# A change to a kernel

A Trainium2 kernel in raw Bass. Each change is traced through the code before it is run; then its result is given, and at the end why.

## The inputs

From the reference program:

~~~python
D_MODEL = 1024
BATCH = 1
SEQ = 1024
DEPTH = 1
DEC_BATCH = 8
DEC_SEQ = 1
PAST_LEN = 8192
PAGE_SIZE = 128
D_MIX = D_MODEL
D_HGRN = D_MIX // 2
D_S5 = D_MIX - D_HGRN
HGRN_HEAD_DIM = 128
HGRN_HEADS = D_HGRN // HGRN_HEAD_DIM
HGRN_CHUNK = 64
S5_GROUP_CH = 16
S5_GROUPS = D_S5 // S5_GROUP_CH
S5_STATE = 64
D_FF = ((8 * D_MODEL // 3 + 127) // 128) * 128
CONV_W = 3
D_IN_PROJ = 4 * D_HGRN + D_S5
ALPHA = (2 * DEPTH) ** 0.25
BETA = (8 * DEPTH) ** -0.25
LN_EPS = 1e-5
RMS_EPS = 1e-6
F_FLOOR = 1e-20
kernel_name = "hymba_hgrn2_s5_convffn_deepnorm_step"
~~~

The reference program's inputs, by name, type and shape:

~~~text
x_prompt: float32 [1, 1024, 1024]
x_sample: float32 [8, 1, 1024]
state_hgrn: float32 [1, 8, 4, 128, 128]
state_s5_re: float32 [1, 8, 32, 64]
state_s5_im: float32 [1, 8, 32, 64]
cache_ffn_conv: float32 [1, 8, 2, 5632]
w_in: float32 [1, 1024, 2560]
hgrn_lb_logits: float32 [1, 512]
hgrn_norm_g: float32 [1, 128]
s5_lambda_re: float32 [1, 32, 64]
s5_lambda_im: float32 [1, 32, 64]
s5_log_dt: float32 [1, 32]
s5_b_re: float32 [1, 32, 64, 16]
s5_b_im: float32 [1, 32, 64, 16]
s5_c_re: float32 [1, 32, 16, 64]
s5_c_im: float32 [1, 32, 16, 64]
s5_d: float32 [1, 512]
w_glu: float32 [1, 512, 512]
w_out: float32 [1, 1024, 1024]
ln1_g: float32 [1, 1024]
ln1_b: float32 [1, 1024]
w_ffn_up: float32 [1, 1024, 5632]
ffn_conv_w: float32 [1, 3, 5632]
ffn_conv_b: float32 [1, 5632]
w_ffn_down: float32 [1, 2816, 1024]
ln2_g: float32 [1, 1024]
ln2_b: float32 [1, 1024]
~~~

## The kernel

This version passes the check below. Parts that the changes do not touch are left out, as marked.

~~~python
import concourse.bass as bass
from concourse import mybir
from contextlib import ExitStack
F32 = mybir.dt.float32
F32R = mybir.dt.float32r
ALU = mybir.AluOpType
ACT = mybir.ActivationFunctionType
P = 128
D = 1024
KD = D // P
TP = 1024
NS = 8
T = TP + NS
NB = 3
CW = T // NB
# ... lines 16 to 18 left out
FF = 2816
JT = FF // P
G = 32
GC = G // HEADS
PR = GC // 2
SS = 64
L = 8
NL = TP // L
UC = NS + NL + NS
HC = NS + 1 + NL
ALPHA = 2.0 ** 0.25
# ... lines 30 to 37 stand in the diff
INV_TWO_PI = 0.15915494309189535
ROUND = 12582912.0
PI_SAFE = 3.1415925
U_N, F_N, GLU_N, OUT_N, FFN_N = 0, 4, 16, 20, 22
# ... lines 42 to 44 left out
HELD = 2 * NB
ACT_LEVEL = 6
LAST_BANKS = [3 * m + b for m, b in LAST[:HELD]]
# ... lines 48 to 53 left out
DIRECT = (14, 15)
# ... lines 55 to 83 left out
        last = len(rows_of(n)) - 1
# ... lines 85 to 108 left out
        elif step in ("a+", "b+"):
# ... lines 110 to 114 left out
        elif step in ("kt", "kv", "o"):
            o.append((step, h - 1))
        elif step in ("f0", "f1", "f2"):
# ... lines 118 to 153 left out
        elif step in ("zh", "zl"):
# ... lines 155 to 179 left out
        for step, slot in zip(S5_STEPS, S5_SLOTS[c]):
# ... lines 181 to 235 left out
        elif s[0] in parts:
# ... lines 237 to 241 left out
    return i % 6 if i else 6 + AHEAD_BANK
# ... lines 243 to 262 stand in the diff
        return [("tile", j, s) for s in range(2)] if j < PLAIN else [("combo", j, x) for x in PREPARED]
    return [(kind, j, m) for m in range(KD)]
JOBS = [w for st in STAGES[1:] for w in weights_of(st)]
HI_COUNT = {w: i + 1 for i, w in enumerate(JOBS)}
LO_COUNT = {w: i + 1 for kinds in (("combo",), ("tile", "down", "last")) for i, w in enumerate(w for w in JOBS if w[0] in kinds)}
SUM_COUNT = {("combo", j, x): len(SUMS) * (j - PLAIN) + i + 1 for j in range(PLAIN, JT) for i, x in enumerate(SUMS)}
def group_count(j, name):
    return len(GROUPS) * (j - PLAIN) + [g for g, _ in GROUPS].index(name) + 1
def piece_count(j, name):
    return len(PIECES) * (j - PLAIN) + PIECES.index(name) + 1
def mix_count(j, name):
    return len(MIXES) * (j - PLAIN) + MIXES.index(name) + 1
def part_of(j):
    return max(q for q, (j0, _) in enumerate(PARTS) if j0 <= j)
# ... lines 277 to 286 left out
LOAD = load_numbers()
# ... lines 288 to 294 stand in the diff
def slot_users():
    before, user = {}, {}
# ... lines 297 to 305 left out
class Lane:
    def __init__(self, eng, own):
        self.eng, self.own, self.count, self.last = eng, own, {}, None
    def __call__(self, ins, event=None, by=1):
# ... lines 310 to 313 left out
        sem = self.own if event is None else event
        ins.then_inc(sem, by)
        key = id(sem)
        self.count[key] = self.count.get(key, 0) + by
        self.last = (sem, self.count[key])
# ... lines 319 to 323 left out
def layer(nc, xT, w_units, w_v, w_glu, w_out, w_up, w_dn, s5q, s5p, dskip, lbl, normg, lnp, convp, s0, cache_old,
          yT, hp, s5st, cache_new, hs, cache_row0):
    ctx = ExitStack()
    with ctx:
        def sb(name, shape, dt=F32, c=ctx):
            return c.enter_context(nc.sbuf_tensor(name, shape, dt))
        def sem(name):
            return ctx.enter_context(nc.semaphore(name))
        XH, XL = sb("XH", [P, KD, T], F32R), sb("XL", [P, KD, T], F32R)
        raw = [sb(f"raw{i}", [P, KD * P]) for i in range(2)]
        wh = [sb(f"wh{i}", [P, KD * P], F32R) for i in range(2)]
        p0 = ExitStack()
        WS = [sb(f"WS{i}", [P, KD * P], F32, p0) for i in range(2)]
# ... lines 337 to 344 left out
        psum = ctx.enter_context(nc.psum_tensor("psum", [P, 8, 512], F32))
# ... lines 346 to 357 left out
        E = sb("E", [P, 2, PR, NL], F32, pa)
# ... lines 359 to 380 left out
        FZ, Q, SG, K, QP, DP, SC = ([even[x], odd[x]] for x in ("FZ", "Q", "SG", "K", "QP", "DP", "SC"))
# ... lines 382 to 394 left out
        TR = sb("TR", [P, KD, T], F32R, p2)
        p2.close()
        R = sb("R", [P, KD, T])
# ... lines 398 to 401 left out
        WOL = [sb(f"WOL{m}", [P, KD * P], F32R, p2) for m in range(2, KD)]
# ... lines 403 to 409 stand in the diff
        p2.close()
# ... lines 411 to 417 stand in the diff
        yscr = nc.dram_tensor("yscr", [HEADS, P, GC * (NS + NL)], F32).ap()
# ... lines 419 to 421 left out
        def sems(names):
            return (sem(x) for x in names.split())
        def two(name):
            return [sem(f"{name}{i}") for i in range(2)]
# ... lines 426 to 450 left out
        acc1, mean1, xc1, sq1, sq1_low, sq_high = sems("acc1 mean1 xc1 sq1 sq1_low sq_high")
# ... lines 452 to 455 left out
        cp_in, cache_out = two("cp_in"), two("cache_out")
        halo, u_full, h0_ready, conv_done, silu_done = sems("halo u_full h0_ready conv_done silu_done")
        a_ready, a_hi, a_lo, row0_out = sems("a_ready a_hi a_lo row0_out")
# ... lines 459 to 465 stand in the diff
        block = ctx.enter_context(nc.Block())
        def banks(slot):
            return psum[:, 3 * slot:3 * slot + 3, 0:CW]
# ... lines 469 to 485 left out
        def blk(b):
            return slice(CW * b, CW * b + CW)
# ... lines 488 to 493 left out
        def half(buf, slot):
            return buf[slot // 2][:, HW * (slot % 2):HW * (slot % 2) + HW]
        def raw_half(x):
            i = int(x[2]) - 1
            return raw[int(x[1]) - 1][:, HW * i:HW * i + HW]
        def in_raw(n):
            return loaded[n % 2], 16 * (n // 2 + 1)
        def used(w):
            kind, j, x = w
            if kind == "combo":
                return group_done, group_count(j, [g for g, c in GROUPS if c == x][-1])
            if kind == "tile":
# ... lines 506 to 533 stand in the diff
            if n < OUT_N:
# ... lines 535 to 539 left out
        def _(sp):
# ... lines 541 to 548 left out
            def store_unit(n):
                sp.wait_ge(*evacuated(n))
                dst = uscr[n] if n < F_N else fscr[n - F_N]
# ... lines 552 to 682 left out
            def weights_in(w):
# ... lines 684 to 686 left out
                if kind == "up":
                    src, width = w_up[2 * j + x], KD * P
                else:
                    j0, nk = PARTS[j]
                    src, width = w_dn[x, :, j0 * P:(j0 + nk) * P], nk * P
# ... lines 692 to 696 left out
            def store_cache(j):
                for s in range(2):
                    sp.wait_ge(*full(j, s))
                    sp.dma_start(cache_new[2 * j + s], ub[s][:, TP:2 + T]).then_inc(cache_out[s], 16)
            def residual_in(q, m):
                if q == 0:
# ... lines 703 to 717 stand in the diff
                sp.dma_start(rscr[m], staged(m)).then_inc(rs_out[STAGE[m]], 16)
# ... lines 719 to 724 left out
            for b0, b1 in ((0, 2), (2, NB)):
                sp.wait_ge(x1_hi, KD * b1)
                for m in range(KD):
                    sp.dma_start(rscr[m][:, CW * b0:CW * b1], R[:, m, CW * b0:CW * b1]).then_inc(r_saved[b0 // 2], 16)
            for (kind, j), before, nxt in zip(STAGES[1:], STAGES, STAGES[2:] + [None]):
                if kind == "up":
                    weights_in((nxt[0], nxt[1], 0))
                    conv_params(j, 0)
                    if before[0] == "up":
                        store_cache(j - 1)
                    weights_in((nxt[0], nxt[1], 1))
# ... lines 736 to 766 stand in the diff
                    for m in range(KD):
                        sp.wait_ge(*stored_down(j - 1, m))
                    sp.wait_ge(group_done, group_count(JT - 1, GROUPS[-1][0]))
                    for m in range(KD):
                        if m >= 4:
                            weights_in(("last", j, m))
                        sp.dma_start(R[:, m, :], rscr[m]).then_inc(row_in[m], 16)
# ... lines 774 to 786 left out
        def _(act):
# ... lines 788 to 965 left out
            def hi(w):
                kind, j, x = w
                for u in BEFORE[w]:
                    if u == ("tile", 0, 0) or u == ("tile", 0, 1):
                        act.wait_ge(mm_done, FFN_N + u[2] + 1)
                    else:
# ... lines 972 to 981 stand in the diff
                    dst, src = wh[2 * j + x][:, :], raw[x][:, :]
                else:
                    act.wait_ge(*in_raw(LOAD[w]))
                    n = PARTS[j][1] * P
                    dst, src = wh[x % 4][:, 0:n], raw[x % 2][:, 0:n]
                act.activation(dst, src, ACT.Copy).then_inc(w_hi, 1)
# ... lines 988 to 1015 left out
            def evacuate_tile(j, s):
# ... lines 1017 to 1026 left out
                act.activation(b3(ub[s][:, 2:2 + T]), banks(s), ACT.Copy).then_inc(u_full, 1)
                act.activation(b3(hb[s][:, :]), banks(s), ACT.Identity, scale=cp[s][:, 2:3], bias=cp[s][:, 3:4]).then_inc(h_full[s], 1)
# ... lines 1029 to 1040 stand in the diff
                act.activation(hb[1][:, :], hb[1][:, :], ACT.Silu).then_inc(silu_done, 1)
            def gated_hi(j):
                q = part_of(j)
# ... lines 1044 to 1054 stand in the diff
                evacuate_tile(0, s)
            for (kind, j), before, nxt in zip(STAGES[1:], STAGES, STAGES[2:] + [None]):
# ... lines 1057 to 1114 stand in the diff
                        act.wait_ge(*stored_down(before[1], 7))
                    tap(j, 1)
                elif kind == "down":
                    silu(before[1])
                    for m in range(4, KD):
                        hi(("down", j, m))
                    for w in todo:
# ... lines 1122 to 1127 stand in the diff
                            gated_hi(JT - 1)
                        act.wait_ge(*in_raw(LOAD["last", j, m]))
                        n = PARTS[j][1] * P
                        act.activation(XH[:, m, 0:n], raw[m % 2][:, 0:n], ACT.Copy).then_inc(w_hi, 1)
            exp_and_ln()
            for s in range(2):
                act.wait_ge(cache_out[s], 16 * JT)
# ... lines 1135 to 1261 left out
        def _(pe):
# ... lines 1263 to 1508 left out
            def three(bank, w, k, xh, xl, start, stop, go_on=False):
                w_h, w_l = w
                for p_, (a, x) in enumerate(((w_h, xh), (w_h, xl), (w_l, xh))):
                    ins = nc.tensor.matmul(psum[:, bank, 0:CW], a[:, k * P:(k + 1) * P], x, start=(start and p_ == 0), stop=(stop and p_ == 2),
                                           skip_group_check=go_on)
                return ins
            def plain_pair(j):
                for s in range(2):
                    pe.wait_ge(*low_done(("tile", j, s)))
                    pe.wait_ge(h_full[s], j)
                    w = wh[2 * j + s], wl[2 * j + s]
                    for k in range(KD):
                        for b in range(NB):
# ... lines 1522 to 1577 stand in the diff
                for m in range(KD):
# ... lines 1579 to 1588 stand in the diff
                        for b in range(NB):
                            last = three(3 * (m % 2) + b, (wh[m % 4], wl[m % 4]), k, AH[:, k, blk(b)], AL[:, k, blk(b)], k == 0, k == nk - 1)
# ... lines 1591 to 1599 left out
            def group(i, ks):
                m, b = LAST[i]
                bank = LAST_BANKS[i % HELD]
# ... lines 1603 to 1610 stand in the diff
            def mean(b):
# ... lines 1612 to 1616 left out
                nc.tensor.matmul(psum[:, 6, 0:CW], ones_ln[:, :], R[:, KD - 1, blk(b)], start=False, stop=True).then_inc(mean2, 1)
            def variance(b):
# ... lines 1619 to 1623 left out
                nc.tensor.matmul(psum[:, 7, 0:CW], ones_ln[:, :], sqacc[:, 1, :], start=False, stop=True).then_inc(var2, 1)
            for i in range(HELD):
                m, b = LAST[i]
# ... lines 1627 to 1641 stand in the diff
                    pe.wait_ge(*low_done(("last", q, m)))
                pe.wait_ge(last_evac, i - HELD + 1)
# ... lines 1644 to 1660 left out
        def _(dve):
# ... lines 1662 to 2027 left out
            def scale_x1(b):
                def low(m):
                    dve.wait_ge(x1_hi, KD * b + m + 1)
                    me(TT(XL[:, m, blk(b)], R[:, m, blk(b)], XH[:, m, blk(b)].bitcast(F32), ALU.subtract), x1_lo)
# ... lines 2032 to 2058 left out
            scale_x1(NB - 1)
            me(dve.memset(ub[0][:, 0:2], 0.0))
# ... lines 2061 to 2088 stand in the diff
                        dve.wait_ge(*in_raw(LOAD["up", j, s]))
                    a, b_, op = raw_half("A11"), raw_half("A21"), ALU.subtract
                elif x == "S2":
                    dve.wait_ge(w_sum, SUM_COUNT["combo", j, "S3"])
                    a, b_, op = raw_half("A22"), s3, ALU.subtract
                elif x == "S1":
                    a, b_, op = raw_half("A21"), raw_half("A22"), ALU.add
                else:
                    dve.wait_ge(w_sum, SUM_COUNT["combo", j, "S2"])
                    a, b_, op = raw_half("A12"), s2, ALU.subtract
# ... lines 2099 to 2111 stand in the diff
                dve.wait_ge(cp_in[s], 16 * (j + 1))
                h_, u_, w = hb[s], ub[s], cp[s]
                STT(h_[:, 0:TP], u_[:, 1:1 + TP], w[:, 1:2], h_[:, 0:TP], ALU.mult, ALU.add)
                STT(h_[:, TP:T], w[:, 12:20], w[:, 1:2], h_[:, TP:T], ALU.mult, ALU.add).then_inc(h0_ready, 1)
                dve.wait_ge(h0_ready, 2 * j + s + 1)
                STT(h_[:, 0:TP], u_[:, 0:TP], w[:, 0:1], h_[:, 0:TP], ALU.mult, ALU.add)
# ... lines 2118 to 2188 stand in the diff
                    for m in range(KD):
                        dve.wait_ge(down_done, KD * j + m + 1)
                        dve.wait_ge(stage_in[STAGE[m]], 16 * (staged_before(j, m) + 2))
# ... lines 2192 to 2195 left out
                            TT(r, r, banks(m % 2), ALU.add).then_inc(down_evac, 1)
                        if m == 0:
# ... lines 2198 to 2213 stand in the diff
            def center(b):
# ... lines 2215 to 2262 left out
    up = [t + JT * s for t in range(JT) for s in range(2)]
# ... lines 2264 to 2296 left out
    down = [2 * t + s for s in range(2) for t in range(JT)]
    rows = cn[down].reshape(2 * FF, 2 + NS).T
# ... lines 2299 to 2303 left out
~~~

## The check

Each version is built for the chip and then run in the instruction-level simulator with its race detector on. The run must end, and the outputs must be finite and agree with the reference within bounds. A version can fail by a data race, a semaphore race, a deadlock, NaN or inf, wrong values, a read of memory that it has not written, or a refusal by the build. The simulator fills memory that was never written with NaN and refuses most reads of bytes that still belong to an earlier tile.

## Change 1, to the kernel above

~~~diff
--- before.py
+++ after.py
@@ -30,8 +30,9 @@
 LN_EPS = 1e-5
 RMS_EPS = 1e-6
 F_FLOOR = 1e-20
-PARTS = [(0, 4), (4, 4), (8, 4), (12, 5), (17, 5)]
-NK = max(n for _, n in PARTS)
+PARTS = [(0, 4), (4, 4), (8, 4), (12, 4), (16, 6)]
+NK = max(n for _, n in PARTS[:-1])
+QW = T // 4
 TWO_PI_1 = 6.28125
 TWO_PI_2 = 0.0019350051879882812
 TWO_PI_3 = 3.019916050e-07
@@ -243,20 +244,24 @@
 KH = KD // 2
 HW = KH * P
 PLAIN = 2
-COMBOS = ("A11", "A12", "S2", "S3", "S1", "A21", "S4", "A22")
-PREPARED = ("A11", "A12", "S3", "S1", "A21", "S2", "S4", "A22")
+COMBOS = ("A11", "S3", "S2", "S1", "A12", "S4", "A22")
+PREPARED = COMBOS
 SUMS = ("S3", "S2", "S1", "S4")
-GROUPS = [("P1", "A11"), ("P2", "A12"), ("E0", "A11"), ("P6", "S2"), ("E1", "A12"), ("P7", "S3"),
-          ("P5", "S1"), ("F0", "A21"), ("F1", "A22"), ("P3", "S4"), ("P4", "A22")]
-PIECES = ("P1", "U2", "E", "U4", "F", "C12")
-STAGE = (0, 1, 2, 3, 4, 0, 1, 4)
-MIXES = ("C11", "C22", "C21")
+GROUPS = [("P10", "A11"), ("P11", "A11"), ("P70", "S3"), ("P60", "S2"), ("P61", "S2"), ("P71", "S3"), ("P50", "S1"),
+          ("P51", "S1"), ("P20", "A12"), ("P21", "A12"), ("P30", "S4"), ("P31", "S4"), ("P40", "A22"), ("P41", "A22")]
+PIECES = ("P10", "P11", "U20", "U21", "U40", "U41", "C120", "C121")
+T_SUMS = ("T10", "T30", "T20", "T40", "T11", "T31", "T21", "T41")
+T_PARTS = ("T30", "T20", "T21", "T31", "T10", "T11", "T40", "T41")
+STAGE = (0, 1, 2, 3, 0, 1, 2, 3)
+MIXES = ("C220", "C221", "C110", "C111", "C210", "C211")
 def stages():
     out = [("up", j) for j in range(PARTS[0][1])]
     for q, (j0, nk) in enumerate(PARTS[1:]):
         out += [("up", j0), ("down", q)] + [("up", j) for j in range(j0 + 1, j0 + nk)]
     return out + [("last", len(PARTS) - 1)]
 STAGES = stages()
+def slot(j, x):
+    return 7 if x == "S4" and j % 2 else COMBOS.index(x)
 def weights_of(stage):
     kind, j = stage
     if kind == "up":
@@ -288,7 +293,7 @@
 def slots_of(w):
     kind, j, x = w
     if kind == "combo":
-        return [COMBOS.index(x)]
+        return [slot(j, x)]
     if kind == "tile":
         return [4 * j + 2 * x, 4 * j + 2 * x + 1]
     return [2 * (x % 4), 2 * (x % 4) + 1]
@@ -403,7 +408,9 @@
         WOH = [sb(f"WOH{m}", [P, KD * P], F32R, p2) for m in range(2, KD)]
         p2.close()
         AH, AL = sb("AH", [P, NK, T], F32R), sb("AL", [P, NK, T], F32R)
-        RS = [sb(f"RS{i}", [P, T]) for i in range(2)]
+        TH = sb("TH", [P, 4, KH, QW], F32R)
+        RS = sb("RS", [P, T])
+        sqacc = RS[:, 0:2 * CW].rearrange("p (i n) -> p i n", i=2)
         wh += [sb(f"wh{i}", [P, KD * P], F32R) for i in range(2, 4)]
         p2 = ExitStack()
         WS += [sb(f"WS{i}", [P, KD * P], F32, p2) for i in range(2, 4)]
@@ -411,7 +418,6 @@
         wl += [sb(f"wl{i}", [P, KD * P], F32R) for i in range(2, 4)]
         ub = [sb(f"ub{i}", [P, 2 + T]) for i in range(2)]
         hb = [sb(f"hb{i}", [P, T]) for i in range(2)]
-        sqacc = sb("sqacc", [P, NB - 1, CW])
         cp = [sb(f"cp{i}", [P, 20]) for i in range(2)]
         uscr = nc.dram_tensor("uscr", [HEADS, P, T], F32).ap()
         fscr = nc.dram_tensor("fscr", [3 * HEADS, P, T], F32).ap()
@@ -459,7 +465,7 @@
         w_hi, c_lo, w_lo, w_sum = sems("w_hi c_lo w_lo w_sum")
         tile_done, group_done, down_done, piece, mix = sems("tile_done group_done down_done piece mix")
         h_full = two("h_full")
-        rs_out = [sem(f"rs_out{i}") for i in range(5)]
+        rs_out = [sem(f"rs_out{i}") for i in range(4)]
         down_evac = sem("down_evac")
         r_saved = two("r_saved")
         t_sum, t_hi, t_lo = sems("t_sum t_hi t_lo")
@@ -506,28 +512,42 @@
                 return tile_done, 2 * (j - 1) + x + 1
             return down_done, KD * j + x + 1
         def staged(m):
-            return (RS[0][:, :], RS[1][:, :], ub[0][:, 2:2 + T], ub[1][:, 2:2 + T], hb[1][:, :])[STAGE[m]]
+            return (RS[:, :], ub[0][:, 2:2 + T], ub[1][:, 2:2 + T], hb[1][:, :])[STAGE[m]]
         def staged_before(q, m):
-            return q if m in (2, 3) else 2 * q + m // 5
+            return 2 * q + m // 4
         def stored_down(q, m):
             return rs_out[STAGE[m]], 16 * (staged_before(q, m) + 1)
         def full(j, s):
             if j < PLAIN:
                 return u_full, 2 * j + s + 1
-            return piece, piece_count(j, "EF"[s])
+            return (mix, mix_count(j, "C221")) if s else (piece, piece_count(j, "C121"))
         def low_done(w):
             return (c_lo if w[0] == "combo" else w_lo), LO_COUNT[w]
-        def ubb(s, b):
-            return ub[s][:, 2 + CW * b:2 + CW * b + CW]
+        def quarter(b):
+            return slice(QW * b, QW * b + QW)
+        def ubq(s, b):
+            return ub[s][:, 2 + QW * b:2 + QW * b + QW]
         def rows(buf, k0, b):
-            return buf[:, k0:k0 + KH, blk(b)]
-        T_SRC = {"T1": (0, 0), "T2": (KH, 1), "T4": (KH, 0), "T3": (0, 1)}
+            return buf[:, k0:k0 + KH, quarter(b)]
+        def t_place(x):
+            k0, b = {"T1": (0, 0), "T2": (KH, 1), "T4": (KH, 0), "T3": (0, 1)}[x[:2]]
+            return k0, 2 * int(x[2]) + b
         def t_sums(x):
-            return rows(R, *T_SRC[x])
+            return rows(R, *t_place(x))
         def t_low(x):
-            return rows(TR, *T_SRC[x])
+            return rows(TR, *t_place(x))
         def t_high(x):
-            return {"T1": rows(TR, 0, 2), "T2": rows(TR, KH, 2), "T3": rows(XH, 0, 1), "T4": rows(XL, 0, 1)}[x]
+            p = int(x[2])
+            if x[:2] in ("T3", "T2"):
+                return TH[:, 2 * p + ("T3", "T2").index(x[:2]), :, :]
+            return rows({"T1": XH, "T4": XL}[x[:2]], 0, 2 * p + 1)
+        def gated(buf, k):
+            if k < NK:
+                return {"H": AH, "L": AL}[buf][:, k, :]
+            return {"H": XH, "L": XL}[buf][:, k - NK, :]
+        held_row = JT - 2
+        def a_row(j):
+            return RS[:, :] if j == held_row else hb[0][:, :]
         def static_source(n):
             if n < GLU_N:
                 return w_units[n], KD * P
@@ -703,15 +723,15 @@
                     for i in range(2):
                         sp.wait_ge(r_saved[i], 16 * KD)
                 else:
-                    sp.wait_ge(*stored_down(q - 1, (5, 6, 2, 3, 7, 5, 6, 7)[m]))
+                    sp.wait_ge(*stored_down(q - 1, 4 + m % 4))
                 j = PARTS[q + 1][0]
-                if m in (2, 3):
+                if m in (1, 2):
                     sp.wait_ge(conv_done, 2 * j + 2)
-                    sp.wait_ge(cache_out[m - 2], 16 * (j + 1))
-                elif m == 4:
+                    sp.wait_ge(cache_out[m - 1], 16 * (j + 1))
+                elif m == 3:
                     sp.wait_ge(a_ready, j + 1)
-                elif m > 4:
-                    sp.wait_ge(*stored_down(q, (0, 1, 4)[m - 5]))
+                elif m > 3:
+                    sp.wait_ge(*stored_down(q, m - 4))
                 sp.dma_start(staged(m), rscr[m]).then_inc(stage_in[STAGE[m]], 16)
             def residual_out(q, m):
                 sp.wait_ge(down_evac, KD * q + m + 1)
@@ -736,31 +756,30 @@
                     conv_params(j, 1)
                     if nxt[0] == "down":
                         residual_in(nxt[1], 0)
-                        residual_in(nxt[1], 1)
                         weights_in(("down", nxt[1], 2))
                         weights_in(("down", nxt[1], 3))
                 elif kind == "down":
                     weights_in(("down", j, 4))
                     store_cache(before[1])
+                    residual_in(j, 1)
                     residual_in(j, 2)
-                    residual_in(j, 3)
                     weights_in(("down", j, 5))
                     residual_out(j, 0)
+                    residual_in(j, 3)
                     weights_in(("down", j, 6))
+                    residual_out(j, 1)
                     residual_in(j, 4)
-                    residual_out(j, 1)
                     weights_in(("down", j, 7))
+                    residual_out(j, 2)
                     residual_in(j, 5)
-                    residual_out(j, 2)
                     weights_in(("up", nxt[1], 0))
+                    residual_out(j, 3)
                     residual_in(j, 6)
-                    residual_out(j, 3)
                     weights_in(("up", nxt[1], 1))
                     residual_out(j, 4)
-                    residual_out(j, 5)
                     residual_in(j, 7)
-                    residual_out(j, 6)
-                    residual_out(j, 7)
+                    for m in range(5, KD):
+                        residual_out(j, m)
                 else:
                     weights_in(("last", j, 2))
                     weights_in(("last", j, 3))
@@ -972,10 +991,10 @@
                         act.wait_ge(*used(u))
                 if kind == "combo" and x[0] == "A":
                     act.wait_ge(*in_raw(LOAD["up", j, int(x[1]) - 1]))
-                    dst, src = half(wh, COMBOS.index(x)), raw_half(x)
+                    dst, src = half(wh, slot(j, x)), raw_half(x)
                 elif kind == "combo":
                     act.wait_ge(w_sum, SUM_COUNT[w])
-                    i = COMBOS.index(x)
+                    i = slot(j, x)
                     dst, src = half(wh, i), half(WS, i)
                 elif kind == "tile":
                     act.wait_ge(*in_raw(LOAD["up", j, x]))
@@ -1029,12 +1048,16 @@
             def take(j, name, group, s, b, bank):
                 act.wait_ge(group_done, group_count(j, group))
                 act.wait_ge(conv_done, 2 * (j - 1) + s + 1)
-                act.activation(ubb(s, b), psum[:, bank, 0:CW], ACT.Copy).then_inc(piece, 1)
+                act.activation(ubq(s, b), psum[:, bank, 0:QW], ACT.Copy).then_inc(piece, 1)
             def tap(j, s):
                 act.wait_ge(cp_in[s], 16 * (j + 1))
-                act.wait_ge(a_lo, j)
-                act.wait_ge(piece, piece_count(j, ("C12", "F")[s]))
-                act.wait_ge(mix, mix_count(j, ("C11", "C21")[s]))
+                if s == 0 and j - 1 == held_row:
+                    act.wait_ge(a_ready, j)
+                elif s == 0:
+                    act.wait_ge(a_lo, j)
+                if s == 0:
+                    act.wait_ge(piece, piece_count(j, "C121"))
+                act.wait_ge(mix, mix_count(j, ("C111", "C211")[s]))
                 act.activation(hb[s][:, :], ub[s][:, 2:2 + T], ACT.Identity, scale=cp[s][:, 2:3], bias=cp[s][:, 3:4]).then_inc(h_full[s], 1)
             def silu(j):
                 act.wait_ge(conv_done, 2 * j + 2)
@@ -1044,11 +1067,10 @@
                 act.wait_ge(a_ready, j + 1)
                 if q:
                     act.wait_ge(down_done, KD * q)
-                act.activation(AH[:, j - PARTS[q][0], :], hb[0][:, :], ACT.Copy).then_inc(a_hi, 1)
+                act.activation(gated("H", j - PARTS[q][0]), a_row(j), ACT.Copy).then_inc(a_hi, 1)
             def high(x):
-                act.wait_ge(t_sum, 4)
-                act.wait_ge(r_saved[1], 16 * KD)
-                if x in ("T3", "T4"):
+                act.wait_ge(t_sum, T_SUMS.index(x) + 1)
+                if x[:2] in ("T1", "T4"):
                     act.wait_ge(tile_done, 2 * (PLAIN - 1))
                 act.activation(t_high(x), t_sums(x), ACT.Copy).then_inc(t_hi, 1)
             for s in range(2):
@@ -1057,58 +1079,67 @@
                 todo = weights_of(nxt) if nxt else []
                 if kind == "up" and j < PLAIN:
                     silu(j - 1)
-                    high("T1")
+                    high("T30")
                     gated_hi(j - 1)
-                    high("T2")
-                    for w in todo[:2]:
+                    for x in T_PARTS[1:4]:
+                        high(x)
+                    for w in todo[:4]:
                         hi(w)
                     evacuate_tile(j, 0)
-                    for w in todo[2:6]:
+                    for w in todo[4:6]:
                         hi(w)
                     evacuate_tile(j, 1)
                     for w in todo[6:]:
                         hi(w)
                 elif kind == "up":
-                    bank = 6 + (j - PLAIN) % 2
-                    if before[0] == "down":
-                        act.wait_ge(*stored_down(before[1], 2))
-                    take(j, "P1", "P1", 0, 0, bank)
+                    after = before[0] == "down"
+                    if after:
+                        act.wait_ge(*stored_down(before[1], 5))
+                    take(j, "P10", "P10", 0, 0, 6)
                     if j == PLAIN:
-                        high("T3")
-                    after = before[0] == "down"
+                        high("T10")
+                    take(j, "P11", "P11", 0, 2, 7)
+                    if j == PLAIN:
+                        high("T11")
                     if nxt[0] == "up" and not after:
                         hi(todo[0])
+                    if after:
+                        act.wait_ge(*stored_down(before[1], 6))
+                    take(j, "U20", "P60", 1, 0, 6)
                     if not after:
                         silu(j - 1)
-                    else:
-                        act.wait_ge(*stored_down(before[1], 3))
-                    take(j, "U2", "P6", 1, 0, bank)
-                    gated_hi(j - 1)
-                    act.wait_ge(cache_out[0], 16 * j)
-                    take(j, "E", "E1", 0, 2, 4)
+                    take(j, "U21", "P61", 1, 2, 7)
+                    if j - 1 != held_row:
+                        gated_hi(j - 1)
+                    if nxt[0] == "up" and after:
+                        hi(todo[0])
                     if j == PLAIN:
-                        high("T4")
-                    early = 2 if j == PLAIN else 3
+                        high("T40")
+                        high("T41")
                     if nxt[0] == "up":
-                        for w in todo[int(not after):early]:
-                            hi(w)
+                        hi(todo[1])
+                        take(j, "U40", "P50", 1, 1, 6)
+                        act.wait_ge(cache_out[1], 16 * j)
+                        hi(todo[2])
+                        take(j, "U41", "P51", 1, 3, 7)
+                        hi(todo[3])
+                        hi(todo[4])
                     else:
                         hi(todo[0])
-                    take(j, "U4", "P5", 1, 1, bank)
+                        take(j, "U40", "P50", 1, 1, 6)
+                        act.wait_ge(cache_out[1], 16 * j)
+                        take(j, "U41", "P51", 1, 3, 7)
+                        hi(todo[1])
+                    take(j, "C120", "P30", 0, 1, 6)
+                    act.wait_ge(cache_out[0], 16 * j)
+                    take(j, "C121", "P31", 0, 3, 7)
                     if nxt[0] == "up":
-                        for w in todo[early:6]:
-                            hi(w)
-                    else:
-                        hi(todo[1])
-                    act.wait_ge(cache_out[1], 16 * j)
-                    take(j, "F", "F1", 1, 2, 5)
-                    if nxt[0] == "down":
+                        hi(todo[5])
+                    elif nxt[0] == "down":
                         hi(todo[2])
-                    take(j, "C12", "P3", 0, 1, bank)
                     tap(j, 0)
                     if nxt[0] == "up":
                         hi(todo[6])
-                        hi(todo[7])
                     elif nxt[0] == "down":
                         hi(todo[3])
                     if after:
@@ -1122,6 +1153,7 @@
                         hi(w)
                 else:
                     act.wait_ge(group_done, group_count(JT - 1, GROUPS[-1][0]))
+                    gated_hi(held_row)
                     for m in range(2, KD):
                         if m == 4:
                             silu(JT - 1)
@@ -1522,56 +1554,61 @@
                             last = three(3 * s + b, w, k, XH[:, k, blk(b)], XL[:, k, blk(b)], k == 0, k == KD - 1)
                     last.then_inc(tile_done, 1)
             def sources(name, k):
-                if name in ("P4", "P5", "P6", "P7"):
-                    x = {"P4": "T4", "P5": "T1", "P6": "T2", "P7": "T3"}[name]
+                p = int(name[2])
+                if name[:2] in ("P4", "P5", "P6", "P7"):
+                    x = {"P4": "T4", "P5": "T1", "P6": "T2", "P7": "T3"}[name[:2]] + name[2]
                     return t_high(x)[:, k, :], t_low(x)[:, k, :]
-                k0, b = {"P1": (0, 0), "P2": (KH, 0), "P3": (KH, 1), "E0": (0, 2), "E1": (KH, 2), "F0": (0, 2), "F1": (KH, 2)}[name]
-                return XH[:, k0 + k, blk(b)], XL[:, k0 + k, blk(b)]
+                k0, b = {"P1": (0, 0), "P2": (KH, 0), "P3": (KH, 1)}[name[:2]]
+                return XH[:, k0 + k, quarter(2 * p + b)], XL[:, k0 + k, quarter(2 * p + b)]
+            def quarters(bank, w, k, xh, xl, start, stop, go_on):
+                w_h, w_l = w
+                for p_, (a, x) in enumerate(((w_h, xh), (w_h, xl), (w_l, xh))):
+                    ins = nc.tensor.matmul(psum[:, bank, 0:QW], a[:, k * P:(k + 1) * P], x, start=(start and p_ == 0), stop=(stop and p_ == 2),
+                                           skip_group_check=go_on)
+                return ins
             def up_pair(j, before):
                 e = j - PLAIN
-                acc = 6 + e % 2
                 for name, combo in GROUPS:
                     pe.wait_ge(*low_done(("combo", j, combo)))
-                    if name == "P1":
-                        if e >= 2:
-                            pe.wait_ge(piece, piece_count(j - 2, "C12"))
+                    product_of, p = name[:2], int(name[2])
+                    if product_of == "P1":
+                        if e:
+                            pe.wait_ge(piece, piece_count(j - 1, f"C12{p}"))
+                        elif p == 0:
+                            pe.wait_ge(xc1, KD * NB)
                         else:
-                            pe.wait_ge(xc1, KD * NB)
                             pe.wait_ge(rstd1, NB)
-                    elif name == "P2":
+                    elif product_of == "P2":
                         if before[0] == "down":
                             pe.wait_ge(down_evac, KD * (before[1] + 1) - 1)
                         elif e:
-                            pe.wait_ge(mix, mix_count(j - 1, "C11"))
+                            pe.wait_ge(mix, mix_count(j - 1, f"C11{p}"))
                         else:
                             pe.wait_ge(h_full[0], PLAIN)
-                    elif name == "E0":
+                    elif product_of == "P7":
                         if before[0] == "down":
                             pe.wait_ge(down_evac, KD * (before[1] + 1))
                         elif e:
-                            pe.wait_ge(piece, piece_count(j - 1, "E"))
+                            pe.wait_ge(mix, mix_count(j - 1, f"C21{p}"))
                         else:
                             pe.wait_ge(h_full[1], PLAIN)
-                    elif name == "P6":
-                        pe.wait_ge(piece, piece_count(j, "P1"))
-                    elif name == "P7" and e:
-                        pe.wait_ge(mix, mix_count(j - 1, "C21"))
-                    elif name == "P5":
-                        pe.wait_ge(piece, piece_count(j, "U2"))
-                    elif name == "F0" and e:
-                        pe.wait_ge(piece, piece_count(j - 1, "F"))
-                    elif name == "P3":
-                        pe.wait_ge(piece, piece_count(j, "U4"))
-                    elif name == "P4":
-                        pe.wait_ge(mix, mix_count(j, "C22"))
-                    if e == 0 and name in ("P4", "P5", "P6", "P7"):
-                        pe.wait_ge(t_lo, {"P5": 1, "P6": 2, "P7": 3, "P4": 4}[name])
-                    bank = {"P1": acc, "P6": acc, "P5": acc, "P3": acc, "P2": 0, "P7": 3, "P4": 3, "E0": 4, "E1": 4, "F0": 5, "F1": 5}[name]
-                    i = COMBOS.index(combo)
+                    elif product_of == "P6":
+                        pe.wait_ge(piece, piece_count(j, f"P1{p}"))
+                    elif product_of == "P5":
+                        pe.wait_ge(piece, piece_count(j, f"U2{p}"))
+                    elif product_of == "P3":
+                        pe.wait_ge(piece, piece_count(j, f"U4{p}"))
+                    else:
+                        pe.wait_ge(mix, mix_count(j, f"C22{p}"))
+                    if e == 0 and product_of in ("P4", "P5", "P6", "P7"):
+                        x = {"P4": "T4", "P5": "T1", "P6": "T2", "P7": "T3"}[product_of] + name[2]
+                        pe.wait_ge(t_lo, T_PARTS.index(x) + 1)
+                    bank = {"P1": 6, "P6": 6, "P5": 6, "P3": 6, "P2": 0, "P7": 3, "P4": 3}[product_of] + p
+                    i = slot(j, combo)
                     w = half(wh, i), half(wl, i)
-                    new, end = name not in ("P6", "P5", "P3", "P4", "E1", "F1"), name not in ("E0", "F0")
+                    go_on = product_of in ("P6", "P5", "P3", "P4")
                     for k in range(KH):
-                        last = three(bank, w, k, *sources(name, k), new and k == 0, end and k == KH - 1, name in ("P6", "P5", "P3", "P4"))
+                        last = quarters(bank, w, k, *sources(name, k), not go_on and k == 0, k == KH - 1, go_on)
                     last.then_inc(group_done, 1)
             def down(q, before):
                 j0, nk = PARTS[q]
@@ -1579,10 +1616,9 @@
                     pe.wait_ge(*low_done(("down", q, m)))
                     if m == 0:
                         pe.wait_ge(a_lo, j0 + nk)
-                        pe.wait_ge(mix, mix_count(before[1], "C11"))
+                        pe.wait_ge(mix, mix_count(before[1], "C111"))
                     elif m == 1:
-                        pe.wait_ge(mix, mix_count(before[1], "C21"))
-                        pe.wait_ge(piece, piece_count(before[1], "F"))
+                        pe.wait_ge(mix, mix_count(before[1], "C211"))
                     else:
                         pe.wait_ge(down_evac, KD * q + m - 1)
                     for k in range(nk):
@@ -1603,8 +1639,8 @@
                 for k in ks:
                     r = slice(k * P, (k + 1) * P)
                     w_h, w_l = (wh[m][:, r], wl[m][:, r]) if m < 2 else (XH[:, m, r], XL[:, m, r])
-                    for p_, (w, x) in enumerate(((w_h, AH), (w_h, AL), (w_l, AH))):
-                        last = nc.tensor.matmul(psum[:, bank, 0:CW], w, x[:, k, blk(b)],
+                    for p_, (w, x) in enumerate(((w_h, "H"), (w_h, "L"), (w_l, "H"))):
+                        last = nc.tensor.matmul(psum[:, bank, 0:CW], w, gated(x, k)[:, blk(b)],
                                                 start=(k == 0 and p_ == 0), stop=(k == nk - 1 and p_ == 2))
                 if k == nk - 1:
                     last.then_inc(last_done, 1)
@@ -1627,15 +1663,15 @@
                 if b == 0:
                     pe.wait_ge(*low_done(("last", q, m)))
                 if i == 0:
-                    pe.wait_ge(a_lo, j0 + nk - 1)
-                    pe.wait_ge(mix, mix_count(JT - 1, "C11"))
+                    pe.wait_ge(a_lo, held_row)
+                    pe.wait_ge(mix, mix_count(JT - 1, "C111"))
                 if i == NB:
-                    pe.wait_ge(mix, mix_count(JT - 1, "C21"))
-                    pe.wait_ge(piece, piece_count(JT - 1, "F"))
-                group(i, range(nk - 1))
-            pe.wait_ge(a_lo, JT)
-            for i in range(HELD):
-                group(i, [nk - 1])
+                    pe.wait_ge(mix, mix_count(JT - 1, "C211"))
+                group(i, range(NK))
+            for k in range(NK, nk):
+                pe.wait_ge(a_lo, j0 + k + 1)
+                for i in range(HELD):
+                    group(i, [k])
             for i in range(HELD, len(LAST)):
                 m, b = LAST[i]
                 if b == 0:
@@ -2061,28 +2097,27 @@
             me(dve.memset(ub[1][:, 0:2], 0.0), halo)
             def combine(dst, a, b_, op):
                 dve.tensor_tensor(dst, a, b_, op).then_inc(t_sum, 1)
-            def low(x, count):
-                dve.wait_ge(t_hi, count)
+            def low(x):
+                dve.wait_ge(t_hi, T_PARTS.index(x) + 1)
                 dve.tensor_tensor(t_low(x), t_sums(x), t_high(x).bitcast(F32), ALU.subtract).then_inc(t_lo, 1)
-            def combine_rows(part):
-                b11, b12, b21, b22 = rows(R, 0, 0), rows(R, 0, 1), rows(R, KH, 0), rows(R, KH, 1)
+            def combine_rows(p, part):
+                b11, b12, b21, b22 = rows(R, 0, 2 * p), rows(R, 0, 2 * p + 1), rows(R, KH, 2 * p), rows(R, KH, 2 * p + 1)
                 if part == 0:
-                    dve.wait_ge(r_saved[0], 16 * KD)
+                    dve.wait_ge(r_saved[p], 16 * KD)
                     combine(b11, b12, b11, ALU.subtract)
                     combine(b12, b22, b12, ALU.subtract)
                     return
-                dve.wait_ge(t_sum, 1)
+                dve.wait_ge(t_sum, 4 * p + 1)
                 combine(b22, b22, b11, ALU.subtract)
-                dve.wait_ge(t_sum, 3)
+                dve.wait_ge(t_sum, 4 * p + 3)
                 combine(b21, b21, b22, ALU.subtract)
             def add_up(j, x):
-                slot = COMBOS.index(x)
                 for u in BEFORE["combo", j, x]:
                     if u == ("tile", 0, 0) or u == ("tile", 0, 1):
                         dve.wait_ge(mm_done, FFN_N + u[2] + 1)
                     else:
                         dve.wait_ge(*used(u))
-                dst = half(WS, slot)
+                dst = half(WS, slot(j, x))
                 s2, s3 = half(WS, COMBOS.index("S2")), half(WS, COMBOS.index("S3"))
                 if x == "S3":
                     for s in range(2):
@@ -2099,13 +2134,13 @@
                 TT(dst, a, b_, op).then_inc(w_sum, 1)
             def low_up(j, x):
                 dve.wait_ge(w_hi, HI_COUNT["combo", j, x])
-                i = COMBOS.index(x)
+                i = slot(j, x)
                 src = raw_half(x) if x[0] == "A" else half(WS, i)
                 TT(half(wl, i), src, half(wh, i).bitcast(F32), ALU.subtract).then_inc(c_lo, 1)
             def gated_lo(j):
                 dve.wait_ge(a_hi, j + 1)
                 k = j - PARTS[part_of(j)][0]
-                TT(AL[:, k, :], hb[0][:, :], AH[:, k, :].bitcast(F32), ALU.subtract).then_inc(a_lo, 1)
+                TT(gated("L", k), a_row(j), gated("H", k).bitcast(F32), ALU.subtract).then_inc(a_lo, 1)
             def conv(j, s):
                 dve.wait_ge(h_full[s], j + 1)
                 dve.wait_ge(*full(j, s))
@@ -2118,71 +2153,87 @@
                 STT(h_[:, TP:T], w[:, 4:12], w[:, 0:1], h_[:, TP:T], ALU.mult, ALU.add).then_inc(conv_done, 1)
             def gate(j):
                 dve.wait_ge(silu_done, j + 1)
-                TT(hb[0][:, :], hb[0][:, :], hb[1][:, :], ALU.mult).then_inc(a_ready, 1)
-            def c11(j):
-                dve.wait_ge(group_done, group_count(j, "P2"))
-                dve.wait_ge(piece, piece_count(j, "P1"))
-                TT(ubb(0, 0), ubb(0, 0), psum[:, 0, 0:CW], ALU.add).then_inc(mix, 1)
-            def c22(j):
-                dve.wait_ge(group_done, group_count(j, "P7"))
-                dve.wait_ge(piece, piece_count(j, "U4"))
-                TT(ubb(1, 1), ubb(1, 1), psum[:, 3, 0:CW], ALU.add).then_inc(mix, 1)
-            def c21(j):
-                dve.wait_ge(group_done, group_count(j, "P4"))
-                dve.wait_ge(piece, piece_count(j, "U2"))
-                TT(ubb(1, 0), ubb(1, 0), psum[:, 3, 0:CW], ALU.add).then_inc(mix, 1)
-            combine_rows(0)
+                if j == held_row:
+                    dve.wait_ge(*stored_down(len(PARTS) - 2, 4))
+                TT(a_row(j), hb[0][:, :], hb[1][:, :], ALU.mult).then_inc(a_ready, 1)
+            def c11(j, p):
+                dve.wait_ge(group_done, group_count(j, f"P2{p}"))
+                dve.wait_ge(piece, piece_count(j, f"P1{p}"))
+                TT(ubq(0, 2 * p), ubq(0, 2 * p), psum[:, p, 0:QW], ALU.add).then_inc(mix, 1)
+            def c22(j, p):
+                dve.wait_ge(group_done, group_count(j, f"P7{p}"))
+                dve.wait_ge(piece, piece_count(j, f"U4{p}"))
+                TT(ubq(1, 2 * p + 1), ubq(1, 2 * p + 1), psum[:, 3 + p, 0:QW], ALU.add).then_inc(mix, 1)
+            def c21(j, p):
+                dve.wait_ge(group_done, group_count(j, f"P4{p}"))
+                dve.wait_ge(piece, piece_count(j, f"U2{p}"))
+                TT(ubq(1, 2 * p), ubq(1, 2 * p), psum[:, 3 + p, 0:QW], ALU.add).then_inc(mix, 1)
+            combine_rows(0, 0)
             conv(0, 0)
             for (kind, j), before, nxt in zip(STAGES[1:], STAGES, STAGES[2:] + [None]):
                 k = nxt[1] if nxt and nxt[0] == "up" else None
                 if kind == "up" and j < PLAIN:
                     conv(j - 1, 1)
-                    combine_rows(1)
+                    combine_rows(0, 1)
                     gate(j - 1)
-                    low("T1", 1)
+                    low("T30")
                     gated_lo(j - 1)
-                    low("T2", 2)
+                    low("T20")
+                    combine_rows(1, 0)
+                    combine_rows(1, 1)
                     low_up(k, "A11")
-                    low_up(k, "A12")
                     add_up(k, "S3")
+                    low("T21")
+                    low("T31")
                     add_up(k, "S2")
-                    conv(j, 0)
                     low_up(k, "S3")
                     add_up(k, "S1")
+                    add_up(k, "S4")
+                    low_up(k, "S2")
+                    conv(j, 0)
                     low_up(k, "S1")
-                    low_up(k, "A21")
-                    add_up(k, "S4")
-                    for x in PREPARED[5:]:
-                        low_up(k, x)
+                    low_up(k, "A12")
+                    low_up(k, "S4")
+                    low_up(k, "A22")
                 elif kind == "up":
                     if before[0] == "up":
                         conv(j - 1, 1)
+                        if j == PLAIN:
+                            low("T10")
+                            low("T11")
+                        if k:
+                            low_up(k, "A11")
+                        gate(j - 1)
+                    if j - 1 != held_row:
+                        gated_lo(j - 1)
+                    if k:
+                        if before[0] == "down":
+                            low_up(k, "A11")
+                        add_up(k, "S3")
+                        add_up(k, "S2")
                     if j == PLAIN:
-                        low("T3", 3)
-                    c11(j)
-                    if k and before[0] == "up":
-                        low_up(k, "A11")
-                    if before[0] == "up":
-                        gate(j - 1)
-                    gated_lo(j - 1)
-                    if k and before[0] == "down":
-                        low_up(k, "A11")
-                    if j == PLAIN:
-                        low("T4", 4)
+                        low("T40")
+                        low("T41")
+                    c22(j, 0)
+                    if k:
+                        low_up(k, "S3")
+                    c22(j, 1)
+                    if k:
+                        add_up(k, "S1")
+                        add_up(k, "S4")
+                        low_up(k, "S2")
+                    c11(j, 0)
+                    if k:
+                        low_up(k, "S1")
+                    c11(j, 1)
                     if k:
                         low_up(k, "A12")
-                        for x in SUMS[:3]:
-                            add_up(k, x)
-                    c22(j)
+                    c21(j, 0)
                     if k:
-                        for x in PREPARED[2:5]:
-                            low_up(k, x)
-                        add_up(k, "S4")
-                        low_up(k, "S2")
-                    c21(j)
+                        low_up(k, "S4")
+                    c21(j, 1)
                     conv(j, 0)
                     if k:
-                        low_up(k, "S4")
                         low_up(k, "A22")
                 elif kind == "down":
                     conv(before[1], 1)
@@ -2198,16 +2249,17 @@
                             gate(before[1])
                         elif m == 5:
                             low_up(k, "A11")
+                            add_up(k, "S3")
                         elif m == 6:
-                            low_up(k, "A12")
-                            for x in SUMS[:2]:
-                                add_up(k, x)
+                            add_up(k, "S2")
+                            low_up(k, "S3")
+                            add_up(k, "S1")
                         elif m == 7:
-                            add_up(k, "S1")
                             add_up(k, "S4")
-                            for x in PREPARED[2:]:
+                            for x in ("S2", "S1", "A12", "S4", "A22"):
                                 low_up(k, x)
                 else:
+                    gated_lo(held_row)
                     conv(JT - 1, 1)
                     gate(JT - 1)
                     gated_lo(JT - 1)
~~~

### Trace

1. Hunks in order.
- Constants: `PARTS` ends in (12,4),(16,6), so `NK`=4 and `QW`=258.
- Tables: seven `COMBOS`, `slot(j, x)` with S4 on half 5 or 7, 14 `GROUPS`, 8 `PIECES`, 6 `MIXES`, `STAGE` over four buffers.
- Tiles: `AH`/`AL` 4 rows, new `TH`, one `RS`, `sqacc` a view of `RS`; `rs_out` four semaphores.
- Helpers: quarter slices, `t_high` in `TH`/`XH`/`XL`, `gated`, `a_row`.
- SP: residual staging order. ACT: `take`, `tap`, `high`, stage order. PE: `up_pair` on banks 0, 1, 3, 4, 6, 7 and the last-stage tail. DVE: combines, lows, mixes, `gate`.

2. Space. `TH` adds 4*4*258*4 = 16512 B. `AH`/`AL` give back 8256, `RS` 4128, `sqacc` 2752. Net growth is 1376 B per partition; the total stands in left-out lines and cannot be formed. `TH`, `AH` and `RS` reuse earlier space, and the first writes of `TH` and `AH` come after `t_sum` or `a_ready`, well past the OUT weights. Later tiles shift by at most 4128 B; what lies under them is not printed.

3. Is R saved before the combines overwrite it? `r_saved[0]` covers columns 0:688, `r_saved[1]` 688:1032. Half p=0 touches 0:516, inside the first. Half p=1 touches 516:1032 and needs both. DVE waited on `r_saved[0]` in `combine_rows(0, 0)` and on `r_saved[1]` in `combine_rows(1, 0)`, so both hold.

4. Do the T counts match? Combine order is T10, T30, T20, T40, T11, T31, T21, T41, equal to `T_SUMS`; `b22` waits `4 * p + 1` and `b21` waits `4 * p + 3`. ACT runs `high` as T30, T20, T21, T31, T10, T11, T40, T41, and DVE runs `low` in that order, equal to `T_PARTS`. The low part goes to `TR` at the place of its own sum. The combines that read a block are issued before its low on DVE, and `t_hi` shows that ACT has read it.

5. `high` lost its wait on `r_saved[1]`. Old T1/T2 went to `TR` block 2; new T2/T3 go to `TH`, and T1/T4 to rows 0-3, quarters 1 and 3, of `XH`/`XL`. P1 reads rows 0-3 at quarters 0 and 2, P2 and P3 read rows 4-7: disjoint. The plain pair reads everything, but `tile_done` 2 is waited on for T1/T4. The removed wait guarded nothing left.

6. PSUM banks. P10 at j=2 waits only on `xc1` for bank 6, P11 adds `rstd1` for bank 7; these fit the mean in 6 and the variance in 7. P60 waits for piece P10, P50 for U20, P30 for U40, so ACT's read of bank 6 is over before each new accumulation; bank 7 is the same with p=1. P4 waits for C22p, so DVE has read P7 before P4 adds. Across stages P2p waits C11p, P7p waits C21p and P1p waits C12p of j-1. After a down stage, 7 evacuations free banks 0-2 and 8 free 3-5. The Trainium skill's PSUM page makes same-bank access by two engines the hazard; the two halves p=0 and p=1 use separate banks, and 258 columns stay under 512.

7. Does `start` on only the first product keep the sum? P1 starts bank 6, then P6, P5, P3 continue it with start False over the same columns. The PSUM page says that a matmul without the first flag accumulates where bits are set. P7 starts bank 3, P4 continues. U2, U4, C12, C22 and C21 come out as the old sums did.

8. Weight halves. SUMS order S3, S2, S1, S4 is DVE's order in all three branches; S2 precedes low S3 and S4 precedes low S2, as needed where `WS` and `wl` share space. ACT's `hi` order and DVE's `low_up` order both follow A11, S3, S2, S1, A12, S4, A22, so `HI_COUNT` and `LO_COUNT` fit.

9. Deadlock at a middle stage, j=5, k=6. DVE: conv(4,1), low A11, then gate on silu. ACT: P10, P11, hi A11, U20, silu. Add S3 waits P71 of j=5, which needs only C211 of j=4. Add S2 waits P61. c22(0) waits U40, which ACT takes after hi S3. Add S1 waits P51, free after U21. Add S4(6) uses half 5, whose preceding user is not S4(5) on half 7, so it does not wait on P31. Then c11, low S1, low A12 (hi waits P21), c21, low S4 (hi after C121), tap, conv, low A22. No cycle.

10. First stage, j=1: add S4(2) wants half 5, freed by tile(1,0) at `tile_done` 1. PE gets there from `h_full` 1 without conv(1,0), so putting S4 before conv closes no loop.

11. Down stage. Staging: RS for m=0,4; ub0 1,5; ub1 2,6; hb1 3,7. For m=1,2 the wait is `conv_done` and `cache_out[m - 1]`, for m=3 `a_ready`, for m>3 `stored_down(q, m - 4)`; counts 16*(2q + m//4 + 1) agree. SP issues out0 before in4, out1 before in5, out2 before in6, out3 before in7. ACT's P10 waits store 5, U20 store 6, tap 1 store 7. Adding S3 at m==5 needs the raw load of the second half; when the down-7 raw buffer is released is in left-out lines.

12. Cache columns 1024:1034 of `ub` lie in quarter 3. U41 and C121 wait `cache_out[1]` and `cache_out[0]` at 16*j. `full` uses C121 and C221, the last quarter-3 writers of the two `ub` tiles. It closes.

13. Held row j=20. `gate(20)` writes RS after `stored_down(3, 4)`, rs_out[0] at 128, the last store from RS. tap(21,0) waits `a_ready` 21 in place of `a_lo` 21, since row 20 is split later. `gated_hi(20)` writes XH row 0 after the last group of j=21; rows 0 and 1 hold no last weights, as `group` reads `XH[:, m, r]` only for m>=2. PE runs k 0-3 on `a_lo` 20, then 4 on 21, 5 on 22. RS becomes `sqacc` for the final normalization, behind those products.

14. The name `slot` is now a module function; shown parameters named `slot` shadow only themselves. The waits in `weights_in` that free raw are left out.

15. The riskiest new access is the gated rows in XH/XL 0 and 1 with RS as holder; the `group_done` wait ahead of `gated_hi(held_row)` and the RS store wait close it. No printed line yields a fault, and the remaining doubt is in unseen raw-release and layout lines. The forecast is a pass.

Verdict before the run: it passes the check (chance of passing: 75 in 100).

### Result

The version passed the check.

## Why change 1 passed

A near version read memory that it had not written, or went out of bounds:

~~~text
RuntimeError: Attempt to read data for sbuf tensor WS1 (id: 13) accessed memory that's potentially conflicting with
  - wl1 (line 332, 
~~~

From that version to this one (the hunks that bear on the fault; 5 others are left out):

~~~diff
--- before.py
+++ after.py
@@ -261,4 +261,6 @@
     return out + [("last", len(PARTS) - 1)]
 STAGES = stages()
+def slot(j, x):
+    return 7 if x == "S4" and j % 2 else COMBOS.index(x)
 def weights_of(stage):
     kind, j = stage
@@ -2117,5 +2118,5 @@
                     else:
                         dve.wait_ge(*used(u))
-                dst = half(WS, slot)
+                dst = half(WS, slot(j, x))
                 s2, s3 = half(WS, COMBOS.index("S2")), half(WS, COMBOS.index("S3"))
                 if x == "S3":
@@ -2188,9 +2189,9 @@
                     low_up(k, "S3")
                     add_up(k, "S1")
+                    add_up(k, "S4")
                     low_up(k, "S2")
                     conv(j, 0)
                     low_up(k, "S1")
                     low_up(k, "A12")
-                    add_up(k, "S4")
                     low_up(k, "S4")
                     low_up(k, "A22")
@@ -2220,4 +2221,5 @@
                     if k:
                         add_up(k, "S1")
+                        add_up(k, "S4")
                         low_up(k, "S2")
                     c11(j, 0)
@@ -2227,5 +2229,4 @@
                     if k:
                         low_up(k, "A12")
-                        add_up(k, "S4")
                     c21(j, 0)
                     if k:
@@ -2254,8 +2255,7 @@
                             low_up(k, "S3")
                             add_up(k, "S1")
-                            low_up(k, "S2")
                         elif m == 7:
                             add_up(k, "S4")
-                            for x in ("S1", "A12", "S4", "A22"):
+                            for x in ("S2", "S1", "A12", "S4", "A22"):
                                 low_up(k, x)
                 else:
~~~

The place most easily broken is S4. `add_up` builds it as `raw_half("A12")` minus `s2`, with `s2 = half(WS, COMBOS.index("S2"))`: index 2, the first half of WS1. `low_up` then writes `half(wl, i)` at the same index.

The message names WS1 as read and wl1 as the other owner, so the tiles overlap. Each low part therefore lands over its sum, and the sum must have no reader left. That rule rests on the message and on the `p2.close()` printed before `wl +=`; the allocation of the first two `wl` tiles is left out.

The near version ran `low_up(k, "S2")` before `add_up(k, "S4")` in all three branches: the first stage, the middle stages, and m == 6 against m == 7 in the down stage. S4 then read bytes that belonged to wl1. Here `add_up(k, "S4")` directly precedes the low part of S2 in each branch, on the same queue.

The earlier sum also needs its own half free. `slot` gives 7 for odd j and 5 for even j, so S4 of the next tile does not take the half that P30 and P31 of this tile still read. No run shown here has the early S4 on a fixed half in the new stage order. The kernel before the change, which passed, had S4 on one fixed half, index 6 of its `COMBOS`, and also ahead of `low_up(k, "S2")`.

On a chip. No chip run of this version is shown, and a pass in the simulator leaves that open.

The trace in hindsight. The forecast was right. Step 8 decided it: "S4 precedes low S2, as needed where `WS` and `wl` share space", in every branch; the message confirms the sharing, which was left conditional there.

Step 9 is false in its example. At j=5 it has "conv(4,1), low A11, then gate on silu", but `PARTS` gives up 4, down 0, up 5, so `before` is a down stage; conv and gate of 4 ran there, and P71 waits `down_evac` 8, not "only C211 of j=4". The order traced fits j=6, k=7.

The layout in step 2, the raw release in steps 11 and 14, and the `sqacc` timing in step 13 rested on left-out lines; the pass settles them for the simulator.

To carry over. When derived operands are reordered and each low part is written over its sum, list every later sum that still reads that one, and check that it is issued before the overwriting line in every stage branch. Check too that the half which the earlier sum takes is already free.
